# A change to a kernel

A Trainium2 kernel in raw Bass. Each change is traced through the code before it is run; then its result is given, and at the end why.

## The inputs

From the reference program:

~~~python
D_MODEL = 1024
BATCH = 1
SEQ = 256
DEPTH = 2
D_FF = 2816
FFN_HALF = 0.5
DN_HEAD_DIM = 128
DN_HEADS = D_MODEL // 128
DN_WIDTH = DN_HEADS * DN_HEAD_DIM
DN_CONV = 4
DN_CHUNK = 64
SB_HEAD_DIM = 128
SB_HEADS = D_MODEL // 128
SB_WIDTH = SB_HEADS * SB_HEAD_DIM
SB_BLOCK = 128
IN_SIZES = (3 * DN_WIDTH, DN_WIDTH, DN_HEADS, DN_HEADS, SB_WIDTH, SB_WIDTH, SB_WIDTH, D_MODEL, D_MODEL)
N_IN = 4 * DN_WIDTH + 2 * DN_HEADS + 3 * SB_WIDTH + 2 * D_MODEL
RMS_EPS = 1e-6
L2_EPS = 1e-6
HEAD_DIM = 64
MLA_HEADS = 6
MLA_NOPE = 64
MLA_ROPE = 32
MLA_V = 64
MLA_Q_RANK = 256
MLA_KV_RANK = 128
ROPE_THETA = 10000.0
MLA_Q_BLOCK = 128
MOBA_HEADS = 6
MOBA_BLOCK = 256
MOBA_TOPK = 3
MOBA_Q_CHUNK = 32
DIL_PATTERNS = ((128, 1), (512, 4), (2048, 16))
DIL_GROUP_HEADS = 4
DIL_HEADS = DIL_GROUP_HEADS * len(DIL_PATTERNS)
N_ALIBI = DIL_HEADS + MOBA_HEADS
N_BRANCHES = 3
NORM_EPS = 1e-6
NEG_INF = -1e30
MLA_IN = MLA_Q_RANK + MLA_KV_RANK + MLA_ROPE
MLA_OUT = MLA_HEADS * MLA_V
def setup_inputs(seed=0):
    out = dict(first_inputs(seed))
    for name, value in second_inputs(seed + 1).items():
        if name != "x":
            out[name + "_2"] = value
    return out
def setup_inputs(seed=0):
    import zlib
    import numpy as np
    out = dict(_drawn_inputs(seed))
    spreads = {}
    factors = {'ffn1_norm_2': 8.0,
     'mix_norm_2': 8.0,
     'q_norm_2': 8.0,
     'kv_norm_2': 8.0,
     'ffn2_norm_2': 8.0,
     'final_norm_2': 5.171}
    for name, (base, spread) in spreads.items():
        noise = np.random.default_rng([zlib.crc32(name.encode()), seed]).standard_normal(out[name].shape)
        drawn = base * np.exp(spread * noise) if base else spread * noise
        out[name] = jnp.asarray(drawn.astype(out[name].dtype))
    for name, factor in factors.items():
        out[name] = (out[name] * factor).astype(out[name].dtype)
    return out
~~~

## The kernel

This version passes the check below. Parts that the changes do not touch are left out, as marked.

~~~python
from contextlib import ExitStack
import numpy as np
import concourse.bass as bass
from concourse import mybir
F32 = mybir.dt.float32
F32R = mybir.dt.float32r
ACT = mybir.ActivationFunctionType
ALU = mybir.AluOpType
AX = mybir.AxisListType
ds = bass.ds
P = 128
D = 1024
# ... lines 13 to 24 left out
def const_table():
    j = np.arange(P)[:, None]
    i = np.arange(P)[None, :]
    parts = {
# ... lines 29 to 33 left out
        "neg_tri": -1.0 * (j >= i),
        "neg_ones": -np.ones((P, P)),
# ... lines 36 to 51 left out
    at, where = 0, {}
# ... lines 53 to 60 left out
    "q_norm_2", "w_uq_2", "kv_norm_2", "w_ukv_2", "w_br_mla_2", "w_br_moba_2", "w_br_dil_2", "w_out_2",
    "ffn2_norm_2", "ffn2_w_gate_2", "ffn2_w_up_2", "ffn2_w_down_2", "final_norm_2",
]
V_DN_OUT, V_SBQ, V_SBK, V_CONV = 0, 1, 2, 3
ROWS1 = V_CONV + 4 * 24
V_QN, V_KVN = 0, 2
ROWS2 = 3
BY_ROWS = ((0, 0), (0, 1), (1, 0), (1, 1))
BY_HALVES = ((0, 0), (1, 0), (0, 1), (1, 1))
MIX1 = ([("zr", 0), ("zr", 1), ("ba", 4096)] + [("k", 1024 + 256 * i) for i in range(4)] + [("q", 256 * i) for i in range(4)]
# ... lines 71 to 78 stand in the diff
        + [("gtr", (3872 + 1024 * b + 512 * n, h)) for n in range(2) for b in range(3) for h in range(2)])
OUT2 = [("brr", (n, h)) for n in range(2) for h in range(2)] + [("out", 0), ("out", 2), ("out", 4)] + [("out_half", 6), ("out_half", 7)]
def width(kind):
    return {"ba": KC * 16, "mvr": 4 * 416, "ckv": KC * 128, "uq": 2 * 576, "kv": 768, "out_half": D}.get(kind, ITEM)
def copies(kind):
    return {"g0": 2, "g1": 2, "b11": 2, "b21": 2, "mvr": 2, "brr": 2}.get(kind, 1)
START = RING
UNIT_PLAN = (("one", 0), ("one", 1), ("two", 2), ("one", 4), ("two", 5), ("one", 7), ("two", 8), ("one", 10))
ONES = [u for kind, u in UNIT_PLAN if kind == "one"]
TWOS = [u for kind, u in UNIT_PLAN if kind == "two"]
# ... lines 89 to 113 left out
class Phase:
    def __init__(self, base, loads, items, before):
        self.base, self.loads, self.items, self.before = base, list(loads), items, before
        self.slots, self.raws = split_slots(items), raw_slots(items)
    def former(self, j, of):
# ... lines 119 to 123 left out
    def freed(self, j):
        return max(self.base + (self.former(j, split_slots) + 1 + START), 1)
    def raw_freed(self, j):
        i = self.former(j, raw_slots)
        if i >= 0 and self.items[i][0] == "b21":
            u = self.items[i][1]
            i = self.items.index(("t3" if u == TWOS[0] else "b22", u))
# ... lines 131 to 154 left out
def build(nc, a, consts_dram, out_dram):
    where = const_table()[1]
    ncol = max(b for _, b in where.values())
    with ExitStack() as ctx:
        top = [(nc.sbuf_base + 63) // 64 * 64]
        def put(name, shape, dt=F32, at=None):
            here = top[0] if at is None else at
            t = nc.alloc_sbuf_tensor_at(name, [P] + shape, dt, offset=here)
            size = 4 * int(np.prod(shape))
            if at is None:
                top[0] = (here + size + 63) // 64 * 64
            assert here + size <= nc.sbuf_usable_end, (name, here + size, nc.sbuf_usable_end)
            return t
# ... lines 168 to 176 left out
        rstd = put("rstd", [NT])
        eps_col = put("eps_col", [4])
        dta = put("dt_alog", [2, LAYERS, HEADS])
        spare = put("spare", [START + 4])
        warm = put("warm", [1])
        zeros = put("zeros", [P], F32R)
        raw = [put(f"raw{s}", [ITEM]) for s in range(RING)]
        w_hi = [put(f"w_hi{s}", [ITEM], F32R) for s in range(RING)]
        w_lo = [put(f"w_lo{s}", [ITEM], F32R) for s in range(RING)]
        xn_at = top[0]
# ... lines 187 to 192 stand in the diff
        hid_lo = [put(f"hid_lo{u}", [2, T], F32R, at=shared + 10240 + 2048 * u) for u in range(2)]
        vrows = put("vrows", [4, P], at=shared + 14336)
        mix_hi = [put(f"x_mixed{i}_hi", [4, P], F32R, at=shared + 16384 + 2048 * i) for i in range(4)]
        mix_lo = [put(f"x_mixed{i}_lo", [4, P], F32R, at=shared + 24576 + 2048 * i) for i in range(4)]
        p1, p5, u2, u3 = (put(name, [512], at=shared + 32768 + 2048 * i)
                          for i, name in enumerate(("product1", "product5", "sum2", "sum3")))
        b12, b22, t14, t2 = (put(name, [ITEM], at=shared + 40960 + 8192 * i)
                             for i, name in enumerate(("block12", "block22", "sum_t1_t4", "sum_t2")))
        w_hi.append(put("w_hi3", [ITEM], F32R, at=shared + 73728))
        w_lo.append(put("w_lo3", [ITEM], F32R, at=shared + 81920))
# ... lines 203 to 206 left out
        C = {k: consts[:, lo:hi] for k, (lo, hi) in where.items()}
        ident, ones = C["ident"], C["ones"]
        bank = [ctx.enter_context(nc.psum_tensor(f"bank{b}", [P, 512], F32)) for b in range(8)]
        pair = [b[:, :].rearrange("p (c t) -> p c t", c=2) for b in bank]
        def sem(name):
            return ctx.enter_context(nc.semaphore(name))
# ... lines 213 to 230 left out
        s_lo = sem("item_lo")
# ... lines 232 to 234 left out
        s_used = sem("item_used")
# ... lines 236 to 273 left out
        def tok(c):
            return slice(P * c, P * c + P)
# ... lines 276 to 281 left out
        def cols(w, at, n=256):
# ... lines 283 to 285 left out
        def bring(sp, slot, dst, src, free=None):
            sp.lower_val(src.offset * 4)
            if free is not None:
                sp.wait_ge(s_lo, free)
            sp.dma_start(dst, src).then_inc(loaded[slot], 16)
# ... lines 291 to 302 left out
        def split_lo(dve, p, j):
            slot, kind = j % RING, p.items[j][0]
            dve.wait_ge(s_hi, p.base + (j + 1))
            dve.tensor_tensor(in_order(kind, slot, w_lo), as_loaded(kind, slot),
                              in_order(kind, slot, w_hi).bitcast(F32), ALU.subtract).then_inc(s_lo, 1)
        def split_lo_half(dve, p, j, h, done):
            slot, n = j % RING, width(p.items[j][0]) // 2
            s = slice(n * h, n * h + n)
            dve.wait_ge(s_hi, p.base + (j + 1))
            dve.tensor_tensor(w_lo[slot][:, s], raw[slot][:, s], w_hi[slot][:, s].bitcast(F32),
                              ALU.subtract).then_inc(done, 1)
        def product(pe, out, a_hi, a_lo, b_hi, b_lo, start, stop, check=False):
            pe.matmul(out, a_hi, b_hi, start=start, stop=False, skip_group_check=check)
            pe.matmul(out, a_hi, b_lo, start=False, stop=False, skip_group_check=check)
            return pe.matmul(out, a_lo, b_hi, start=False, stop=stop, skip_group_check=check)
# ... lines 318 to 359 left out
        def half(n):
            return slice(512 * n, 512 * n + 512)
        def turned_x(order, c):
            t, n = order[c]
            s = slice(4 * n, 4 * n + 4)
# ... lines 365 to 393 left out
        def first_gain_dve(dve, c):
            t, n = BY_HALVES[c]
            dve.wait_ge(s_xT, c + 1)
            dve.tensor_tensor(b4[2 * t + n], b4[2 * t + n], bc(C["first_gain"][:, 4 * n:4 * n + 4], P),
                              ALU.mult).then_inc(s_x0, 1)
        def low_dve(dve, q, c, order):
            src, hi, lo = turned_x(order, c)
            dve.wait_ge(s_xhi, 4 * q + (c + 1))
            dve.tensor_tensor(lo, src, hi.bitcast(F32), ALU.subtract).then_inc(s_xlo, 1)
        def high_act(act, q, c, order):
            src, hi, _ = turned_x(order, c)
# ... lines 405 to 408 left out
            act.activation(hi, src, ACT.Copy).then_inc(s_xhi, 1)
# ... lines 410 to 416 left out
        def turn_pe(pe, q, c, order):
            t, n = order[c]
            if q:
                pe.wait_ge(s_xg, 4 * (q - 1) + (c + 1))
                src = xg[:, c, :]
            else:
                pe.wait_ge(s_xpart[min(c, 2)], 16)
                src = x[:, t, half(n)]
            for k in range(4):
                mm = pe.transpose(b4[2 * t + n][:, k, :], src[:, P * k:P * k + P], ident)
# ... lines 427 to 449 left out
        def first_ffn_act(act, p):
            def second_item(h, done):
                s = slice(1024 * h, 1024 * h + 1024)
# ... lines 453 to 469 left out
            root_act(act, slice(0, NT))
            act.activation(warm[:, :], eps_col[:, 0:1], ACT.Silu)
        def first_ffn_dve(dve, p, update):
            def low(h, ready, count, done):
                dve.wait_ge(ready, count)
                dve.tensor_tensor(first_rows(w_lo, h), first_rows(raw, h), first_rows(w_hi, h).bitcast(F32),
                                  ALU.subtract).then_inc(done, 1)
            def second_item(h, ready, count, done):
                s = slice(1024 * h, 1024 * h + 1024)
                dve.wait_ge(ready, count)
                dve.tensor_tensor(w_lo[1][:, s], raw[1][:, s], w_hi[1][:, s].bitcast(F32), ALU.subtract).then_inc(done, 1)
# ... lines 481 to 500 left out
        def to_ffn_act(act, q, p):
# ... lines 502 to 509 left out
            root_act(act, slice(0, NT))
# ... lines 511 to 527 left out
        def from_mixer_act(act, q, p):
# ... lines 529 to 540 left out
            root_act(act, slice(0, NT))
        def from_mixer_dve(dve, q, p, update):
# ... lines 543 to 547 left out
            dve.tensor_tensor(first_rows(w_lo, 0), first_rows(raw, 0), first_rows(w_hi, 0).bitcast(F32),
                              ALU.subtract).then_inc(s_late_lo, 1)
# ... lines 550 to 571 left out
            pe.wait_ge(s_gains, 16 * n_gains)
            for b in range(4):
                n = ROWS1 if b < 2 else ROWS2
                mm = pe.transpose(bank[7][:, P * b:P * b + n], vrows[0:n, b, :], ident[0:n, 0:n])
            mm.then_inc(s_vT, 1)
        def vecs_dve(dve):
            dve.wait_ge(s_vT, 1)
            for b in range(4):
                n = ROWS1 if b < 2 else ROWS2
                ins = dve.tensor_copy(vecs[b // 2][:, b % 2, 0:n], bank[7][:, P * b:P * b + n])
# ... lines 582 to 587 stand in the diff
            act.wait_ge(s_x, 4 * q + (c + 1))
            act.activation(squared[:, t, half(n)], x[:, t, half(n)], ACT.Square,
                           accum_out=squares[:, c:c + 1]).then_inc(s_sq, 1)
            act.drain()
        def token_root_act(act, q, t):
            act.wait_ge(s_base, NT * (q // 3) + (t + 1))
            act.activation(root[:, t:t + 1], squares[:, 2 * t + 1:2 * t + 2], ACT.Sqrt, bias=mean_square[:, t:t + 1],
                           scale=1.0 / D).then_inc(s_root, 1)
        def to_mixer_act(act, q, p, high_of_rows):
            split_hi(act, p, 0)
# ... lines 598 to 646 left out
        def ffn_sp(sp, p, q, f, gain_row, gate_w, gate_at, up_w, up_at, down_w):
            if f:
                bring_gain(sp, p, gain_row)
            def block(dst, k, u, free, done, of=s_lo):
                at = dst[:, :].rearrange("p (k s n) -> p k s n", k=4, s=2)
                k = slice(4 * k, 4 * k + 4)
# ... lines 653 to 667 left out
            if f == 0:
                dst = raw[0][:, :].rearrange("p (k s n) -> p k s n", k=4, s=2)
                for k, signal in ((slice(0, 2), s_first), (slice(2, 4), loaded[0])):
# ... lines 671 to 707 left out
        def gate_done(f, u, t):
            return f * UNITS * 2 + HIDE_ORDER.index((u, t)) + 1
        def hide_done(f, u, t):
            return f * UNITS + [v for v, tt in HIDE_ORDER if tt == t].index(u) + 1
# ... lines 712 to 719 left out
        def count(kinds, f, u, kind):
            return len(kinds) * (len(TWOS) * f + TWOS.index(u)) + (kinds.index(kind) + 1)
        def mixed_count(f, i):
            return 4 * f + MIXED.index(i) + 1
        def ffn_pe(pe, p, q, f):
# ... lines 725 to 730 left out
            def bank_free(u, t):
                kind, before = UNIT_PLAN[UNIT_PLAN.index(("one", u)) - 1] if ("one", u) in UNIT_PLAN else ("one", u - 1)
# ... lines 733 to 900 left out
        def third_sum_pool(pool, gate_w, gate_at, up_w, up_at):
            u = TWOS[0]
            at = b12[:, :].rearrange("p (k s n) -> p k s n", k=4, s=2)
            lower = slice(4, 8)
# ... lines 905 to 910 left out
        def ffn_act(act, p, q, f):
            h0 = turned_before(f)
            def hi(kind, u):
                j = FFN_AT[kind, u]
                if kind in LOADED_ALONE:
                    src = {"t1": t14, "t2": t2, "b22": b22, "t3": b12, "t4": t14}[kind]
                    if kind == "b22":
                        act.wait_ge(s_block22, 32 * (len(TWOS) * f + TWOS.index(u) + 1))
# ... lines 919 to 922 left out
                else:
                    src = raw[p.raws[j]]
                    act.wait_ge(loaded[p.raws[j]], p.loaded(j))
                act.wait_ge(s_used, p.freed(j))
                act.activation(w_hi[p.slots[j]][:, :], src[:, :], ACT.Copy).then_inc(s_hi, 1)
            def gate(u, t, src, dst):
                act.activation(dst, src, ACT.Silu, scale=rstd[:, t:t + 1]).then_inc(s_gact, 1)
            def first_gate(u):
                act.wait_ge(s_gu, f * len(ONES) + ONES.index(u) + 1)
# ... lines 932 to 1011 left out
        def ffn_dve(dve, p, q, f):
            h0 = turned_before(f)
            def lo(kind, u):
                j = FFN_AT[kind, u]
                if kind in LOADED_ALONE:
                    src = {"t1": t14, "t2": t2, "b22": b22, "t3": b12, "t4": t14}[kind]
                else:
                    src = raw[p.raws[j]]
                dve.wait_ge(s_hi, p.base + (j + 1))
                dve.tensor_tensor(w_lo[p.slots[j]][:, :], src[:, :], w_hi[p.slots[j]][:, :].bitcast(F32),
                                  ALU.subtract).then_inc(s_lo, 1)
# ... lines 1023 to 1028 left out
            def lo_hidden_rows(t):
                dve.wait_ge(s_hhi, h0 + UNITS + t)
                dve.tensor_tensor(hid_lo[0][:, :, tok(t)], pair[6][:, :, tok(t)], hid_hi[0][:, :, tok(t)].bitcast(F32),
                                  ALU.subtract).then_inc(s_hlo, 1)
            def lo_hidden(u):
                par = u % 2
                dve.wait_ge(s_hhi, h0 + u + 1)
                dve.tensor_tensor(hid_lo[par][:, :, :], pair[6 + par], hid_hi[par][:, :, :].bitcast(F32),
                                  ALU.subtract).then_inc(s_hlo, 1)
            def blocks_loaded(u):
                return 32 * (len(TWOS) * f + TWOS.index(u) + 1)
# ... lines 1040 to 1065 left out
            def mixed_lo(i):
                dve.wait_ge(s_xsumhi, mixed_count(f, i))
                dve.tensor_tensor(mix_lo[i][:, :, :], mixed[i][:, :, :], mix_hi[i][:, :, :].bitcast(F32),
                                  ALU.subtract).then_inc(s_xsumlo, 1)
            def first_ones():
                x21 = p1[:, :].rearrange("p (k t) -> p k t", k=4)
                dve.wait_ge(s_xcopy, f + 1)
                mix(0, b4[3], x21, ALU.subtract)
                mix(2, x21, b4[0], ALU.subtract)
# ... lines 1075 to 1080 left out
                mix(3, mixed[1][:, :, :], b4[1], ALU.subtract)
# ... lines 1082 to 1122 left out
            def two(u):
# ... lines 1124 to 1132 left out
                dve.tensor_tensor(u2[:, :], bank[4][:, :], p1[:, :], ALU.subtract).then_inc(s_outs, 1)
# ... lines 1134 to 1136 left out
                dve.tensor_tensor(u2[:, :], u2[:, :], bank[5][:, :], ALU.subtract).then_inc(s_outs, 1)
                lo("g0", u + 2)
                used("t3", u)
                dve.tensor_tensor(u3[:, :], bank[4][:, :], p1[:, :], ALU.subtract).then_inc(s_outs, 1)
                dve.wait_ge(s_copied, count(COPIES, f, u, "p5"))
                dve.wait_ge(s_outs, count(OUTS, f, u, "u3"))
                dve.tensor_tensor(p5[:, :], u3[:, :], p5[:, :], ALU.subtract).then_inc(s_outs, 1)
                used("t4", u)
                dve.tensor_tensor(u3[:, :], bank[5][:, :], u3[:, :], ALU.subtract).then_inc(s_outs, 1)
# ... lines 1146 to 1216 left out
        outer = put("outer", [32 * 32], at=early + 8192)
        XdT = put("diag_inverse_t", [32, 32], at=early + 8192)
        Ti = put("inv", [NT, HEADS, 64], at=early)
        Ui = put("inv_t", [NT, HEADS, P], at=early + 4096)
        w0 = put("w0", [HEADS, P], at=shared + 57344)
        st1 = put("state1", [HEADS, P], at=shared + 61440)
        coupled = qT[:, :, 0:P]
        w1 = qT[:, :, 0:P]
        o_sq = [put(f"o_sq{c}", [HEADS, P], at=shared + 16384 + 4096 * c) for c in range(NT)]
# ... lines 1226 to 1231 stand in the diff
                        ("lnss", 8), ("ninv", 8), ("negc", 8), ("kend", 8), ("ssk", 8), ("ssq", 8), ("sso", 8),
                        ("rso", 8), ("alog_e", 8), ("egc", 8)):
            small[name] = put("sm_" + name, [2, n], at=small_at)
            small_at += 8 * n
        sb_ss = put("sb_sums", [4], at=small_at)
        sb_root = put("sb_root", [4], at=small_at + 32)
        sb_rn = put("sb_rnorm", [4], at=small_at + 64)
        ba_rows = put("ba_rows", [T], at=small_at + 128)
        ident_r = put("ident_r", [P], F32R, at=small_at + 128 + 1024)
# ... lines 1241 to 1279 left out
        s_oss = sem("o_sums")
        s_oroot = sem("o_root")
        s_on = sem("o_normed")
        s_oat = sem("o_turned")
        s_oalo = sem("oa_lower")
        s_sbsq = sem("sb_squares")
        s_sbss = sem("sb_sums")
        s_sbroot = sem("sb_root")
        s_sbt = sem("sb_turned")
        s_sbr = sem("sb_ready")
# ... lines 1290 to 1295 stand in the diff
        s_obhi = sem("ob_upper")
        s_oblo = sem("ob_lower")
        s_gsig = sem("gate_b_ready")
        s_pair = sem("pair_first_tokens")
        s_afirst = sem("branch_a_first_tokens")
        s_mt = sem("merged_turned")
        s_mg = sem("merged_ready")
        s_mhi = sem("merged_upper")
        s_mlo = sem("merged_lower")
        N1 = len(MIX1)
# ... lines 1306 to 1308 left out
        UNREAD1 = [MIX1.index(("svr", (at, 0))) for at in (6160, 6672)]
        READ_ACT = N1 - 1 - READ_DVE - 12 - len(UNREAD1)
        BY_PAIRS = ("gb", "b", "z", "ga")
        PAIRS = [j for j in range(N1) if KINDS1[j] in BY_PAIRS and MIX1[j][1][1] == 1]
        PAIR0 = PAIRS[0] - 1
        BANK_USERS = [j for j in range(PAIR0) if j - 1 not in UNREAD1]
        K0, BA0, Q0, V0 = (KINDS1.index(k) for k in ("k", "ba", "q", "v"))
        GB0, B0, GA0 = (KINDS1.index(k) for k in ("gb", "b", "ga"))
        SBQ, SBK, Z = ([j for j, k in enumerate(KINDS1) if k == kind] for kind in ("sbq", "sbk", "z"))
        SBV = [j + 1 for j in UNREAD1 for _ in range(2)]
        FIRST_COLUMNS = slice(3072, 3584)
# ... lines 1320 to 1327 left out
        def read_by(j):
# ... lines 1329 to 1332 left out
            return s_read, READ_ACT, sum(KINDS1[i] not in BY_DVE + BY_CONV for i in range(j + 1) if i not in UNREAD1)
        def bank1(j):
            return BANK_USERS.index(j if j in BANK_USERS else j - 1) % 2
        def wait_pair_bank(pe, l, j, t):
            if j > PAIR0:
                wait_read(pe, l, j - 2 + t)
            else:
                former = max(i for i in BANK_USERS if bank1(i) == t)
                wait_read(pe, l, former + (former in UNREAD1))
        def wait_first_tokens(engine, l, j):
            engine.wait_ge(s_pair, l * len(PAIRS) + (PAIRS.index(j) + 1))
        def wait_read(engine, l, j):
            signal, per_layer, count = read_by(j)
            engine.wait_ge(signal, l * per_layer + count)
        def bring_phase(sp, p, parts, before=None):
            for j, (kind, arg) in enumerate(p.items):
# ... lines 1349 to 1351 left out
                for dst, src in parts(kind, arg, raw[j % RING]):
                    bring(sp, j % RING, dst, src, free)
# ... lines 1354 to 1386 left out
        def store_l(sp, l, G):
            sp.wait_ge(s_la, l * 4 + (2 * G + 2))
            g = slice(4 * G, 4 * G + 4)
            sp.dma_start(l_dram.rearrange("p (c h) n -> p c h n", c=NT)[:, :, g, :], Mi[:, :, g, :]).then_inc(s_ld, 16)
        def load_blocks(sp, l):
            sp.wait_ge(s_ld, 32 * l + 32)
            sp.wait_ge(s_qd, l * 2 + 2)
            for b in range(4):
                s = slice(32 * b, 32 * b + 32)
                sp.dma_start(Ed[16 * b:16 * b + 16, :, :],
                             l_dram[s, :, s].rearrange("j s i -> s j i")).then_inc(s_blk, 16)
        def store_inverses(sp, l):
            sp.wait_ge(s_zero, 32)
            sp.wait_ge(s_solve, l * 2 + 1)
            for b in range(3):
                s, x_ = slice(32 * b, 32 * b + 32), slice(16 * b, 16 * b + 16)
# ... lines 1403 to 1405 left out
            for b in range(4):
                s, x_ = slice(32 * b, 32 * b + 32), slice(16 * b, 16 * b + 16)
                sp.dma_start(u_dram[s, :, s].rearrange("j s i -> s j i"), XdT[x_, :, :]).then_inc(s_indt, 16)
        def load_inverses(sp, l):
            sp.wait_ge(s_ind, 48 * l + 48)
            sp.dma_start(Ti[:, :, :, :].rearrange("p c h n -> p (c h) n"), t_dram).then_inc(s_inv, 16)
            sp.wait_ge(s_indt, 64 * l + 64)
            sp.dma_start(Ui[:, :, :, :].rearrange("p c h n -> p (c h) n"), u_dram).then_inc(s_invt, 16)
        def mixer1_pe(pe, pm, po, q, l):
            pe.wait_ge(s_rest, 16 * n_rest)
            first_tokens(pe, pm, q)
            for j in range(2, N1):
                kind, slot = KINDS1[j], j % RING
                if kind == "a":
# ... lines 1420 to 1426 stand in the diff
                if j == B0:
                    pe.wait_ge(s_oblo, l * 8 + 8)
                pe.wait_ge(s_lo, pm.base + (j + 1 + START))
                if kind == "ba":
                    mm = features(pe, slot, pair[bank1(j)][0:16, :, :], xn_hi, xn_lo, n=16, m=16)
                elif kind == "svr":
                    by_weight_rows(pe, slot, bank[bank1(j)][:, :], MIX1[j][1][1], 1)
                    mm = by_weight_rows(pe, slot, bank[2][:, :], MIX1[j][1][1], 0)
                elif kind in ("sbq", "sbk"):
                    mm = tokens(pe, slot, pair[bank1(j)], xn_hi, xn_lo)
# ... lines 1437 to 1449 left out
                if 2 <= j - Q0 <= 5:
                    turn_kq_pe(pe, l, 4 + j - Q0 - 2)
                if j == K0:
                    turn_ba_pe(pe, l)
                if j == K0 + 9:
                    delta_gates_pe(pe, l)
                if 0 <= j - SPREAD0 < 4:
                    spread_pe(pe, l, j - SPREAD0)
                if 0 <= j - VTURN0 < 4:
                    turn_v_pe(pe, l, j - VTURN0)
# ... lines 1460 to 1468 stand in the diff
                    if j == SBQ[r] + 1:
                        turn_sb_pe(pe, l, 2 * r)
                    if j == SBK[r] + 1:
                        turn_sb_pe(pe, l, 2 * r + 1)
                if j >= LEVEL0:
                    delta_pe(pe, l, j - LEVEL0)
            return out1_pe(pe, po, l)
        def turn_kq_pe(pe, l, n):
            src = (kT, qT)[n // 4]
# ... lines 1478 to 1481 left out
            for c in range(NT):
                for h in range(2):
                    mm = pe.transpose(b4[KQ_BANK[n % 2]][:, 2 * c + h, :], src[:, 2 * i + h, tok(c)], ident)
# ... lines 1485 to 1490 left out
        def delta_gates_pe(pe, l):
            pe.wait_ge(s_sm_d, l * 3 + 2)
            g = small["graw"][:, :, :]
            pe.matmul(bank[6][:, 0:16], C["triu"], g, start=True, stop=True)
# ... lines 1495 to 1537 left out
        def stick_bank(r, i):
            return bank[(6, 3)[r % 2] + i]
        def stick_scores_pe(pe, l, r):
# ... lines 1541 to 1543 left out
            else:
                pe.wait_ge(s_oblo, l * 8 + (2 * r - 2))
            for i in range(2):
                h, b = 2 * r + i, stick_bank(r, i)
                if l == 0 and r == 0:
                    pe.wait_ge(s_masks, 1)
                pe.matmul(b[:, :].rearrange("p (a n) -> p a n", a=4)[:, 0:3:2, :], ident_r[:, :],
                          over(neg_r[:, :], 2), start=True, stop=False, skip_group_check=True)
                pe.matmul(b[:, 0:256], sk_[:, h, 0:P], sq_[:, h, :], start=False, stop=False, skip_group_check=True)
                pe.matmul(b[:, 256:384], sk_[:, h, P:T], sq_[:, h, P:T], start=False, stop=False,
# ... lines 1554 to 1565 stand in the diff
            for i in range(2):
                h, b, w = 2 * r + i, stick_bank(r, i), sticks[r % 2][:, i, :]
                pe.wait_ge(s_w, l * 8 + (h + 1))
                v = sv[:, :, P * h:P * h + P]
                pe.matmul(b[:, 0:256], v[:, 0, :], w[:, 0:256], start=True, stop=False, skip_group_check=True)
                pe.matmul(b[:, 128:256], v[:, 1, :], w[:, 256:384], start=False, stop=True,
                          skip_group_check=True).then_inc(s_pv, 1)
        def small_blocks(b, m):
            return bank[b][:, :].rearrange("p (c h n) -> p c h n", c=512 // (HEADS * m), h=HEADS)
        def delta_pe(pe, l, step):
# ... lines 1576 to 1680 left out
        def mixer1_act(act, pm, po, q, l):
# ... lines 1682 to 1687 left out
            def take_pair(kind, column, t):
                n = (column - {"gb": 8208, "z": 3072, "ga": 7184}[kind]) // 512
                dst, func = {"gb": (gate_b, ACT.Copy), "z": (zs, ACT.Silu), "ga": (gate_a, ACT.Sigmoid)}[kind]
# ... lines 1691 to 1694 left out
                               ACT.Silu).then_inc(s_silu, 1)
            for j, (kind, arg) in enumerate(pm.items):
                if 3 <= j - K0 <= 6:
                    kq_squares_act(act, l, j - K0 - 3)
                if 3 <= j - Q0 <= 6:
                    kq_squares_act(act, l, 4 + j - Q0 - 3)
                if j == GATES_ACT:
                    delta_gates_act(act, l)
                if j == K0 + 13:
                    delta_decays_act(act, l)
# ... lines 1705 to 1714 stand in the diff
                    delta_act(act, l, j - LEVEL0 - 1)
                if kind in BY_PAIRS:
                    if arg[1]:
                        if kind != "b":
                            wait_first_tokens(act, l, j)
                            take_pair(kind, arg[0], 0)
                        act.wait_ge(s_used, pm.base + (j + 1 + START))
                        if kind != "b":
                            take_pair(kind, arg[0], 1)
                    b = None
# ... lines 1725 to 1727 left out
                if kind in ("k", "q", "v"):
                    i = [x for x in range(N1) if KINDS1[x] in "kqv"].index(j)
# ... lines 1730 to 1737 left out
                elif kind in ("sbq", "sbk"):
                    n = (SBQ if kind == "sbq" else SBK).index(j) * 2 + (kind == "sbk")
# ... lines 1740 to 1744 left out
                elif kind == "svr" and j not in UNREAD1:
                    at = 512 * UNREAD1.index(j - 1)
# ... lines 1747 to 1793 left out
                act.wait_ge(s_qd, l * 2 + 1)
            act.activation(egb[:, :, :], b4[2], ACT.Exp).then_inc(s_egb, 1)
        def stick_logs_act(act, l, r):
            both = sticks[r % 2]
            if r >= 2:
                act.wait_ge(s_pv, l * 8 + (2 * r - 2))
            for i in range(2):
                act.wait_ge(s_z, l * 8 + (2 * r + i + 1))
                act.activation(both[:, i, :], stick_bank(r, i)[:, 0:384], ACT.Abs)
            act.drain()
# ... lines 1804 to 1809 stand in the diff
                act.activation(sticks[r % 2][:, i, :], stick_bank(r, i)[:, 0:384], ACT.Exp).then_inc(s_w, 1)
        def stick_out_act(act, l, r):
            for i in range(2):
                h = 2 * r + i
                act.wait_ge(s_pv, l * 8 + (h + 1))
                act.activation(ob_hi[:, h, :], stick_bank(r, i)[:, 0:256], ACT.Copy).then_inc(s_obhi, 1)
        def delta_act(act, l, step):
            def wait_pe(n):
                act.wait_ge(s_dnp, l * 10 + n)
            def copy(dst, banks, done):
# ... lines 1820 to 1863 left out
        def mixer1_dve(dve, pm, po, q, l):
            dve.wait_ge(s_rest, 16 * n_rest)
            for j, (kind, arg) in enumerate(pm.items):
                if 0 <= j - PRODUCT0 - 1 < 4:
                    l_and_attention_dve(dve, l, j - PRODUCT0 - 1)
                if 3 <= j - K0 <= 6:
                    kq_sums_dve(dve, l, j - K0 - 3)
                if 3 <= j - Q0 <= 6:
                    kq_sums_dve(dve, l, 4 + j - Q0 - 3)
                if j - K0 in (6, 8, 10, 14):
                    delta_gates_dve(dve, l, j - K0)
# ... lines 1875 to 1881 stand in the diff
                    if j == SBK[r] + 2:
                        sb_ready_dve(dve, l, 2 * r + 1)
                for r in range(4):
                    if j == SBK[r] + 3:
                        stick_softplus_dve(dve, l, r)
                if j >= LEVEL0 + 1:
                    delta_dve(dve, l, j - LEVEL0 - 1)
                if j == GATES_ACT:
                    split_lo(dve, pm, j + 2)
                if kind in "kqv":
# ... lines 1892 to 1894 left out
                if kind in ("sbq", "sbk"):
                    n = (SBQ if kind == "sbq" else SBK).index(j) * 2 + (kind == "sbk")
                    sb_sums_dve(dve, l, n)
                if kind == "b" and arg[1]:
                    part_b = half(arg[0] // 512)
                    if j == B0 + 1:
                        dve.wait_ge(s_gsig, l + 1)
                    for t in range(NT):
                        if t == 0:
                            wait_first_tokens(dve, l, j)
                        else:
                            dve.wait_ge(s_used, pm.base + (j + 1 + START))
                        dve.tensor_tensor(gate_b[:, t, part_b], bank[t][:, :], gate_b[:, t, part_b],
# ... lines 1908 to 1913 stand in the diff
                    split_lo(dve, po, j + 3 - N1)
                if kind in ("sbq", "sbk"):
                    sb_scale_dve(dve, l, j, n)
            return out1_dve(dve, pm, po, l)
        def conv_weight(l, i, back, c):
            col = V_CONV + 24 * (3 - back) + (8, 0, 16)[i // 4] + 2 * (i % 4) + c
            return vecs[0][:, l, col:col + 1]
        def conv_dve(dve, l, j):
            i = [x for x in range(N1) if KINDS1[x] in "kqv"].index(j)
            src, acc = pair[bank1(j)], conv_acc[i % 2]
            dve.wait_ge(s_tap, l * 12 + (i + 1))
            for back in range(1, 4):
                for c in range(2):
                    ins = dve.scalar_tensor_tensor(
                        out=acc[:, c, back:T], in0=src[:, c, 0:T - back], scalar=conv_weight(l, i, back, c),
# ... lines 1929 to 1937 left out
        def delta_gates_dve(dve, l, j):
# ... lines 1939 to 1954 left out
            if j == 10:
# ... lines 1956 to 1960 left out
                dve.tensor_tensor(small["kend"][:, :, :], bank[6][:, 16:32].rearrange("p (c h) -> p c h", c=2),
                                  small["key"][:, :, :], ALU.subtract).then_inc(s_sm_d, 1)
# ... lines 1963 to 1965 left out
        def logs_dve(dve, l, p):
# ... lines 1967 to 1970 left out
            for h in range(4):
                ins = dve.scalar_tensor_tensor(out=De[p % 2][:, h, :], in0=b4[2][:, h, :],
                                               scalar=small["key"][:, c, 4 * G + h:4 * G + h + 1], in1=C["decay_mask"],
                                               op0=ALU.subtract, op1=ALU.add)
            ins.then_inc(s_dm, 1)
        def l_and_attention_dve(dve, l, p):
# ... lines 1977 to 1979 left out
            for i in range(2):
                o, h, d = key_products(p, i), slice(4 * G + 2 * i, 4 * G + 2 * i + 2), De[p % 2][:, 2 * i:2 * i + 2, :]
# ... lines 1982 to 2003 left out
            r, is_k = n // 2, n % 2
            dst = (sq_, sk_)[is_k][:, 2 * r:2 * r + 2, :]
            col = (V_SBQ, V_SBK)[is_k]
            dve.wait_ge(s_sbt, l * 8 + (n + 1))
            dve.tensor_scalar(dst, pair[5], vecs[0][:, l, col:col + 1], float(P) ** 0.5 if is_k else 1.0, ALU.mult,
                              ALU.mult).then_inc(s_sbr, 1)
        def stick_softplus_dve(dve, l, r):
            dve.wait_ge(s_ln, l * 4 + (r + 1))
            for i in range(2):
# ... lines 2013 to 2018 stand in the diff
                dve.wait_ge(s_obhi, l * 8 + (h + 1))
                dve.tensor_tensor(ob_lo[:, h, :], stick_bank(r, i)[:, 0:256], ob_hi[:, h, :].bitcast(F32),
                                  ALU.subtract).then_inc(s_oblo, 1)
        def delta_dve(dve, l, step):
            def wait_pe(n):
                dve.wait_ge(s_dnp, l * 10 + n)
            if step == 1:
                wait_pe(L5B)
                out = small_blocks(5, 32)
# ... lines 2028 to 2071 left out
            if step == 11:
                out_gain = vecs[0][:, l, V_DN_OUT:V_DN_OUT + 1]
                for i in range(4):
                    dve.wait_ge(s_oat, l * 2 + (i // 2 + 1))
                    src, s = pair[(6, 7, 2, 3)[i]], slice(2 * i, 2 * i + 2)
                    dve.tensor_scalar(oa_hi[:, s, :], src, out_gain, None, ALU.mult)
                    dve.drain()
                    dve.scalar_tensor_tensor(out=oa_lo[:, s, :], in0=src, scalar=out_gain,
                                             in1=oa_hi[:, s, :].bitcast(F32), op0=ALU.mult,
                                             op1=ALU.subtract).then_inc(s_oalo, 1)
        def out1_dve(dve, pm, po, l):
# ... lines 2083 to 2091 left out
            def merged_lo(n):
                for t in range(NT):
                    dve.wait_ge(s_mhi, l * 4 + (2 * n + t + 1))
                    s = slice(4 * n, 4 * n + 4)
                    dve.tensor_tensor(xn_lo[:, s, tok(t)], b4[4 + 2 * n + t], xn_hi[:, s, tok(t)].bitcast(F32),
                                      ALU.subtract).then_inc(s_mlo, 1)
# ... lines 2098 to 2114 left out
        def mixer1_pool(pool, l):
            for p in range(4):
# ... lines 2117 to 2120 left out
                pool.tensor_tensor(gt[p % 2][:, :, :], over(C["triu"], 4),
# ... lines 2122 to 2128 left out
        def solve_pool(pool, l):
# ... lines 2130 to 2136 left out
            for j in range(31):
# ... lines 2138 to 2143 left out
                ins = pool.tensor_tensor(below, below, t, ALU.subtract)
# ... lines 2145 to 2161 left out
        S = put("scores", [3, 384], at=shared + 79872)
# ... lines 2163 to 2211 left out
        MOB0, CKV, DIL0, UQ, UKV, GATE0 = (KINDS2.index(k) for k in ("mob", "ckv", "dil", "uq", "kv", "gtr"))
        DVR = KINDS2.index("dvr")
        UNREAD2 = (UQ, UKV, DVR)
        READ2 = N2 - len(UNREAD2)
        DVR_COLUMNS = slice(3360, 3872)
# ... lines 2217 to 2220 left out
        def wait_bank2(pe, l, j):
            if j == DVR + 1 or j >= GATE0:
                return
            former = max(i for i in range(j) if bank2(i) == bank2(j) and i not in UNREAD2)
            pe.wait_ge(s2_read, reads2(l, former))
# ... lines 2226 to 2314 left out
        def pair_values_pe(pe, l, p):
# ... lines 2316 to 2319 left out
            for e in range(2):
                pe.matmul(bank[7][64 * e:64 * e + 64, 0:T], v2[:, 0, v[e]:v[e] + 64], PT[:, e, 0:T], start=True,
                          stop=False, skip_group_check=True)
            for e in range(2):
                pe.matmul(bank[7][64 * e:64 * e + 64, P:T], v2[:, 1, v[e]:v[e] + 64], PT[:, e, T:384], start=False,
                          stop=True, skip_group_check=True).then_inc(s_G, 1)
# ... lines 2326 to 2346 left out
        def values_pe(pe, l, n):
            pe.wait_ge(s_L, l * 8 + n // 2)
            pe.wait_ge(s_F, l * 16 + (n + 2))
            for b in range(3):
                for t in range(NT):
                    for e in range(2):
                        v = units[n + e][1][b][2]
                        q = slice(P * t, T)
                        probs = probs_turned(n + e)[:, b, (slice(0, T), slice(T, 384))[t]]
                        mm = pe.matmul(bank[7][64 * e:64 * e + 64, q], v2[:, t, v:v + 64], probs,
                                       start=(b == 0 and t == 0), stop=(b == 2 and t == 1), skip_group_check=True)
# ... lines 2358 to 2364 left out
        def exp_act(act, l, n):
            for c, cut in enumerate((slice(0, P), slice(P, 384))):
# ... lines 2367 to 2390 left out
        def out_lo_dve(dve, l, n):
# ... lines 2392 to 2394 left out
            dve.tensor_tensor(lo[:, i, :], bank[7][:, 0:T], hi[:, i, :].bitcast(F32), ALU.subtract).then_inc(s_L, 1)
        def max_dve(dve, l, n):
# ... lines 2397 to 2400 left out
            for b, (_, _, _, table, slope) in enumerate(heads):
                dve.scalar_tensor_tensor(out=S[:, b0 + b, :], in0=C[table], scalar=float(slope),
                                         in1=bank[3 + b0 + b][:, 0:384], op0=ALU.mult, op1=ALU.add)
            dve.drain()
            for c, cut in enumerate((slice(0, P), slice(P, 384))):
# ... lines 2406 to 2412 left out
        def probs_dve(dve, l, n):
            if n < 12:
                dve.wait_ge(s_C, l * 16 + (n + 1))
                at = slice(2 * (n % 2), 2 * (n % 2) + 2)
                dve.reciprocal(rden[:, at], den[:, at])
                dve.drain()
            for c, cut in enumerate((slice(0, P), slice(P, 384))):
# ... lines 2420 to 2483 left out
        def project2(pe, kind, slot, b, half):
# ... lines 2485 to 2487 left out
            for kc in range(KC):
                if kind == "dv":
                    tk = slice(P * half, P * half + P)
# ... lines 2491 to 2508 left out
        def up_kv_pe(pe, l):
# ... lines 2510 to 2520 left out
            for t in range(NT):
                pe.wait_ge(s_upr, l * 8 + (t + 2))
                w = [x_[slot][:, 0:768].rearrange("p (h n) -> p h n", h=6)[:, :, 64:128] for x_ in (w_hi, w_lo)]
                tk = slice(P * t, P * t + P)
# ... lines 2525 to 2622 left out
        def mixer2_dve(dve, pm, po, q, l):
            for j, (kind, _) in enumerate(MIX2):
# ... lines 2625 to 2657 left out
                if j == CKV + 4:
                    dve.wait_ge(s_lhi, l + 1)
                    dve.tensor_tensor(c_lo[:, :, :], latent[:, :, :], c_hi[:, :, :].bitcast(F32),
                                      ALU.subtract).then_inc(s_llo, 1)
            return out2_dve(dve, po, l)
        HALVES_SWAPPED = [(i + 16) % 32 for i in range(32)]
        def rope_dve(dve, l, i):
# ... lines 2665 to 2668 left out
            m, rot = 1 if i == 0 else 2, slice(64, 96)
# ... lines 2670 to 2672 left out
            dve.tensor_tensor(turned[rot, 0:m, :], turned[rot, 0:m, :], over(C["sin"], m)[rot], ALU.mult)
            dve.tensor_tensor(t, t, over(C["cos"], m)[rot], ALU.mult)
# ... lines 2675 to 2736 left out
        def out2_dve(dve, po, l):
# ... lines 2738 to 2759 left out
            def merged_lo(n):
                for t in range(NT):
                    dve.wait_ge(s2_mhi, l * 4 + (2 * n + t + 1))
                    s = slice(4 * n, 4 * n + 4)
                    dve.tensor_tensor(xn_lo[:, s, tok(t)], b4[TURNED_BANK[n] + t], xn_hi[:, s, tok(t)].bitcast(F32),
                                      ALU.subtract).then_inc(s2_mlo, 1)
# ... lines 2766 to 2804 left out
        def bring_small(sp):
# ... lines 2806 to 2814 left out
            rest = slice(P + KC, where["causal"][0])
# ... lines 2816 to 2923 left out
            last_rstd(1)
            dve.drain()
            dve.scalar_tensor_tensor(out=xg[:, 3, :], in0=x[:, 1, half(1)], scalar=rstd[:, 1:2], in1=gain[:, half(1)],
                                     op0=ALU.mult, op1=ALU.mult).then_inc(s_y, 1)
        @block.gpsimd
        def _(pool):
            third_sum_pool(pool, *ffn_weights[0, 0](0)[0:4])
            pool.wait_ge(s_rest, 16 * n_rest)
            for l in range(LAYERS):
                mixer1_pool(pool, l)
# ... lines 2934 to 2940 stand in the diff
    drams = {n: nc.dram_tensor(n, v.shape, mybir.dt.from_np(v.dtype), kind="ExternalInput").ap()
             for n, v in arrays.items()}
    out = nc.dram_tensor("out_0", (1, T, D), F32, kind="ExternalOutput").ap()
    build(nc, {n: drams[f"in_{n}"] for n in INPUTS}, drams["in_consts"], out)
    return run_bass_kernel_spmd(nc, [arrays], core_ids=[0]).results[0]["out_0"]
~~~

## The check

Each version is built for the chip and then run in the instruction-level simulator with its race detector on. The run must end, and the outputs must be finite and agree with the reference within bounds. A version can fail by a data race, a semaphore race, a deadlock, NaN or inf, wrong values, a read of memory that it has not written, or a refusal by the build. The simulator fills memory that was never written with NaN and refuses most reads of bytes that still belong to an earlier tile. The race detector takes semaphore waits and drains, with what follows from them, as order. Queue order serves between TensorE's matmuls and transposes, except in the row-tile case below; on another engine it does not order a compute instruction's write after an earlier compute instruction's read, whatever the distance. It also counts as data races, when nothing orders them, two engines on one PSUM bank and 32-partition quadrant, reads included; two matmuls from different row tiles of one tiling mode into one bank and quadrant; and two Pool instructions in which different Q7 cores both read or both write the same 16 partitions, the cores being counted from each operand's start partition. A wait on an engine's compute instruction covers its earlier compute instructions. Most reads of SBUF or PSUM bytes last written under another tensor's name are refused, padding included.

## Change 1, to the kernel above

~~~diff
--- before.py
+++ after.py
@@ -71,8 +71,8 @@
         + [("v", 2048 + 256 * i) for i in range(4)]
         + [("sbq", 4112), ("sbk", 5136), ("sbq", 4368), ("sbk", 5392), ("svr", (6160, 0)), ("svr", (6160, 1)),
            ("sbq", 4624), ("sbk", 5648), ("sbq", 4880), ("sbk", 5904), ("svr", (6672, 0)), ("svr", (6672, 1))]
-        + [("gb", (8208 + 512 * n, h)) for n in range(2) for h in range(2)] + [("b", (512 * n, h)) for n in range(2) for h in range(2)]
-        + [("z", (3584, h)) for h in range(2)] + [("ga", (7184 + 512 * n, h)) for n in range(2) for h in range(2)] + [("a", (0, 0))])
+        + [("gb", (8208 + 512 * n, h)) for n in range(2) for h in range(2)] + [("z", (3584, h)) for h in range(2)]
+        + [("b", (512 * n, h)) for n in range(2) for h in range(2)] + [("ga", (7184 + 512 * n, h)) for n in range(2) for h in range(2)] + [("a", (0, 0))])
 OUT1 = [("a", (0, 1)), ("a", (512, 0)), ("a", (512, 1))] + [("out", 0), ("out", 2)] + [("out_half", i) for i in range(4, 8)]
 MIX2 = ([("mvr", 0), ("mvr", 1)] + [("mob", 416 + 256 * i) for i in range(3)] + [("cq", 0), ("ckv", 256)]
         + [("dilx" if i in (1, 4) else "dil", 1568 + 256 * i) for i in range(6)] + [("dv", 3104), ("uq", 0), ("kv", 0), ("dvr", 0), ("dvr", 1)]
@@ -187,6 +187,7 @@
         xn_hi = put("xn_hi", [KC, T], F32R)
         xn_lo = put("xn_lo", [KC, T], F32R)
         shared = top[0]
+        beyond = shared + 94208
         gate_act = put("gate_act", [NT, 256], at=shared)
         hidden = [put(f"hidden{u}", [NT, 256], at=shared + 2048 + 2048 * u) for u in range(2)]
         hid_hi = [put(f"hid_hi{u}", [2, T], F32R, at=shared + 6144 + 2048 * u) for u in range(2)]
@@ -582,6 +583,8 @@
             ins.then_inc(s_vecs, 1)
             dve.wait_ge(s_rest, 16 * n_rest)
             dve.tensor_copy(ident_r[:, :], ident)
+            dve.tensor_copy(tri_r[:, :], C["neg_tri"])
+            dve.tensor_copy(all_r[:, :], C["neg_ones"])
             dve.tensor_copy(neg_r[:, :], C["sb_neg"]).then_inc(s_masks, 1)
         def chunk_square_act(act, q, c):
             t, n = BY_ROWS[c]
@@ -1226,6 +1229,10 @@
         oa_hi = put("oa_hi", [KC, T], F32R, at=shared + 24576)
         oa_lo = put("oa_lo", [KC, T], F32R, at=shared + 32768)
         sticks = [put("stick0", [2, 384], at=gain_at), put("stick1", [2, 384], at=shared + 86016)]
+        soft_hi = put("soft_hi", [2, 384], F32R, at=beyond + 6144)
+        soft_lo = put("soft_lo", [2, 384], F32R, at=beyond + 9216)
+        tri_r = put("neg_tri_r", [P], F32R, at=beyond + 5120)
+        all_r = put("neg_ones_r", [P], F32R, at=beyond + 5632)
         small_at = shared + 89088
         small = {}
         for name, n in (("u", 16), ("absu", 16), ("softp", 16), ("graw", 8), ("gcum", 8), ("key", 8),
@@ -1290,6 +1297,8 @@
         s_z = sem("stick_scores")
         s_ln = sem("stick_logs")
         s_sp = sem("stick_softplus")
+        s_sphi = sem("stick_softplus_hi")
+        s_splo = sem("stick_softplus_lo")
         s_R = sem("stick_sums")
         s_w = sem("stick_weights")
         s_pv = sem("stick_out")
@@ -1420,7 +1429,8 @@
                     first_branch_a(pe, pm, l)
                     continue
                 if j in BANK_USERS:
-                    wait_read(pe, l, BANK_USERS[BANK_USERS.index(j) - 2])
+                    former = BANK_USERS[BANK_USERS.index(j) - 2]
+                    wait_read(pe, l, former + (former in UNREAD1))
                 if j == UNREAD1[0]:
                     pe.wait_ge(s_egb, l * 2 + 2)
                     pe.wait_ge(s_dm, l * 4 + 4)
@@ -1460,9 +1470,9 @@
                 if 0 <= j - PRODUCT0 < 4:
                     products_pe(pe, l, j - PRODUCT0)
                 for r in range(4):
+                    if j == SBK[r] + 6:
+                        stick_out_pe(pe, l, r)
                     if j == SBK[r] + 5:
-                        stick_out_pe(pe, l, r)
-                    if j == SBK[r] + 4:
                         stick_sums_pe(pe, l, r)
                     if j == SBK[r] + 2:
                         stick_scores_pe(pe, l, r)
@@ -1554,12 +1564,13 @@
                           skip_group_check=True).then_inc(s_z, 1)
         def stick_sums_pe(pe, l, r):
             for i in range(2):
-                b, w = stick_bank(r, i), sticks[r % 2][:, i, :]
-                pe.wait_ge(s_sp, l * 8 + (2 * r + i + 1))
-                for out, m, src in ((slice(0, 256), "neg_tri", w[:, 0:256]),
-                                    (slice(128, 256), "neg_ones", w[:, 256:384]),
-                                    (slice(256, 384), "neg_tri", w[:, 256:384])):
-                    mm = pe.matmul(b[:, out], C[m], src, start=False, stop=True, skip_group_check=True)
+                b = stick_bank(r, i)
+                if i == 0:
+                    pe.wait_ge(s_splo, l * 4 + (r + 1))
+                for half_ in (soft_hi, soft_lo):
+                    pe.matmul(b[:, 0:384], tri_r[:, :], half_[:, i, :], start=False, stop=True, skip_group_check=True)
+                    mm = pe.matmul(b[:, 128:256], all_r[:, :], half_[:, i, 256:384], start=False, stop=True,
+                                   skip_group_check=True)
                 mm.then_inc(s_R, 1)
         def stick_out_pe(pe, l, r):
             wait_read(pe, l, SBV[r])
@@ -1705,10 +1716,12 @@
                 if j - SPREAD0 - 1 in (1, 3):
                     row_decays_act(act, l, (j - SPREAD0 - 1) // 2)
                 for r in range(4):
+                    if j == SBK[r] + 7:
+                        stick_out_act(act, l, r)
                     if j == SBK[r] + 6:
-                        stick_out_act(act, l, r)
-                    if j == SBK[r] + 5:
                         stick_weights_act(act, l, r)
+                    if j == SBK[r] + 4:
+                        stick_halves_act(act, l, r)
                     if j == SBK[r] + 3:
                         stick_logs_act(act, l, r)
                 if j >= LEVEL0 + 1:
@@ -1804,6 +1817,11 @@
             act.activation(both[:, :, :], both[:, :, :], ACT.Exp, scale=-1.0)
             act.drain()
             act.activation(both[:, :, :], both[:, :, :], ACT.Ln, bias=eps_col[:, 2:3]).then_inc(s_ln, 1)
+        def stick_halves_act(act, l, r):
+            act.wait_ge(s_sp, l * 8 + (2 * r + 2))
+            if l or r:
+                act.wait_ge(s_R, l * 8 + 2 * r)
+            act.activation(soft_hi[:, :, :], sticks[r % 2][:, :, :], ACT.Copy).then_inc(s_sphi, 1)
         def stick_weights_act(act, l, r):
             for i in range(2):
                 act.wait_ge(s_R, l * 8 + (2 * r + i + 1))
@@ -1875,7 +1893,7 @@
                 if 0 <= j - VTURN0 - 1 < 4:
                     rhs_dve(dve, l, j - VTURN0 - 1)
                 for r in range(4):
-                    if j == SBK[r] + 6:
+                    if j == SBK[r] + 7:
                         stick_out_dve(dve, l, r)
                     if j == SBQ[r] + 2:
                         sb_ready_dve(dve, l, 2 * r)
@@ -1908,6 +1926,9 @@
                                           ALU.mult).then_inc(s_readv, 1)
                 if 1 <= j <= LATE and j != GATES_ACT:
                     split_lo(dve, pm, j + 2)
+                for r in range(4):
+                    if j == SBK[r] + 4:
+                        stick_halves_dve(dve, l, r)
                 if LATE <= j < N1 - 3:
                     split_lo(dve, pm, j + 3)
                 elif N1 - 3 <= j < N1 - 1:
@@ -2013,6 +2034,10 @@
                 w = sticks[r % 2][:, i, :]
                 dve.scalar_tensor_tensor(out=w, in0=stick_bank(r, i)[:, 0:384], scalar=0.0, in1=w,
                                          op0=ALU.max, op1=ALU.add).then_inc(s_sp, 1)
+        def stick_halves_dve(dve, l, r):
+            dve.wait_ge(s_sphi, l * 4 + (r + 1))
+            dve.tensor_tensor(soft_lo[:, :, :], sticks[r % 2][:, :, :], soft_hi[:, :, :].bitcast(F32),
+                              ALU.subtract).then_inc(s_splo, 1)
         def stick_out_dve(dve, l, r):
             for i in range(2):
                 h = 2 * r + i
@@ -2934,7 +2959,7 @@
 def kernel(**inputs):
     import concourse.bacc as bacc
     from concourse.bass_utils import run_bass_kernel_spmd
-    nc = bacc.Bacc("TRN2", target_bir_lowering=False, num_devices=1)
+    nc = bacc.Bacc("TRN2", target_bir_lowering=False, num_devices=1, dynamic_dma_scratch_size=4096)
     arrays = {f"in_{n}": np.ascontiguousarray(inputs[n]) for n in INPUTS}
     arrays["in_consts"], where = const_table()
     arrays["in_consts"][:, slice(*where["first_gain"])] = inputs["ffn1_norm"][0].reshape(KC, P).T
~~~

### Trace

1. The hunks in order.
- MIX1: the two "z" items move in front of the four "b" items.
- `beyond = shared + 94208`, a new SBUF base.
- `vecs_dve`: two copies fill `tri_r` and `all_r` before the copy that increments `s_masks`.
- New float32r tensors `soft_hi`, `soft_lo` ([2, 384]) and `tri_r`, `all_r` ([128]) above `beyond`.
- New semaphores `s_sphi` and `s_splo`.
- `mixer1_pe`: the bank wait moves one item on when `former` is in `UNREAD1`.
- PE schedule: sums at SBK[r]+5, out at +6.
- `stick_sums_pe`: float32r matmuls on `soft_hi`/`soft_lo`, waiting on `s_splo`.
- ACT schedule: halves at +4, weights at +6, out at +7.
- New `stick_halves_act`.
- DVE: out at +7, halves at +4.
- New `stick_halves_dve`.
- `dynamic_dma_scratch_size=4096`.

2. Indices. zr 0-1, ba 2, k 3-6, q 7-10, v 11-14. Then sbq 15, sbk 16, sbq 17, sbk 18, svr 19-20, sbq 21, sbk 22, sbq 23, sbk 24, svr 25-26, gb 27-30. The new order gives z 31-32, b 33-36, ga 37-40, a 41. SBK = [16, 18, 22, 24], UNREAD1 = [19, 25], SBV = [20, 20, 26, 26], PAIR0 = 27, and B0 moves from 31 to 33. BANK_USERS is 0..26 without 20 and 26.

3. Space, in bytes per partition. `tri_r` takes beyond+5120..5632, `all_r` 5632..6144, `soft_hi` 6144..9216 and `soft_lo` 9216..12288, with no overlap. The end is shared+106496. The scratch falls from 16 KiB to 4 KiB, which frees 12288 bytes, equal to the growth above `beyond`. The value of `shared` cannot be formed from the printed lines. The small tensors sum to n = 48 + 13×8 = 152, so they take 1216 bytes from 89088 to 90304. `ident_r` ends at 91968. The place of `neg_r` and the second mixer's tensors are left out. The Pool-issued loads in `third_sum_pool` are also left out, so their fit in the smaller scratch cannot be judged.

4. Timetable for r = 0..3.
- PE: scores at 18, 20, 24, 26; sums at 21, 23, 27, 29; out at 22, 24, 28, 30.
- ACT: logs at 19, 21, 25, 27; halves at 20, 22, 26, 28; weights at 22, 24, 28, 30; out at 23, 25, 29, 31.
- DVE: softplus at 19, 21, 25, 27; halves at 20, 22, 26, 28; out at 23, 25, 29, 31.
On PE the stick work follows the item's matmuls. On ACT it opens the trip. On DVE the halves follow `split_lo(j+2)`.

5. `soft_hi` and `soft_lo` are single buffers shared by all r. Is a rewrite ordered after PE's reads? For r = 1, `stick_halves_act` waits `s_R >= 2`, both increments of sums(0). For l = 1, r = 0 it waits `s_R >= 8`, the last sums of layer 0. The DVE write of `soft_lo` waits `s_sphi`, which follows that wait, and DVE's read of `soft_hi` precedes sums through `s_splo`. The counts agree: four increments of `s_sphi` and `s_splo` per layer, and `s_sp >= 2r+2` covers both i. The later write of `sticks` by weights(r) waits `s_R`, which follows `s_splo` and `s_sphi`.

6. Constants and values. `tri_r` and `all_r` are written before the instruction that increments `s_masks`, and scores(0) waits on it. The 384-column `tri_r` matmul merges the two former `neg_tri` matmuls over columns 0:256 and 256:384. The `all_r` matmul keeps output 128:256 from source 256:384. The parts hi and lo add up to the fp32 value, and -1 and 0 are exact.

7. The new bank wait. For j = 22, BANK_USERS holds 19, 21, 22 at positions 19, 20, 21, so former = 19 and the wait is for the read of item 20. That item wrote `bank[bank1(20)]`, the same bank as `bank1(19)`. ACT reads it at its trip 20, so the wait can be met.

8. Can scores(2) hang on `s_oblo`? At PE trip 24 the loop runs r = 1 out, then r = 2 scores, which waits `s_oblo >= 2r-2 = 2`. That count comes from DVE out(0) at DVE trip 23, which needs ACT out(0) at ACT trip 23, which needs PE out(0) at trip 22. PE item 24 needs `split_lo(24)`, issued at DVE trip 22 or earlier. Nothing points forward. Scores(3) at 26 needs DVE trip 25, ACT trip 25 and PE out(1) at 24, which also lies behind it.

9. Out(2) at PE trip 28 waits for the read of item 26 (ACT trip 26) and `s_w >= 5`, from ACT trip 28's opening. That needs sums(2) at PE trip 27, which needs DVE halves(2) at 26, ACT halves(2) at 26, softplus(2) at 25 and sums(1) at 23. All of these are earlier. ACT trip 22 runs weights(0), then halves(1); both need PE trip 21, and halves(1) also needs softplus(1) at DVE trip 21. ACT logs(2) at 25 waits `s_pv >= 2`, met at PE trip 22. Logs(3) at 27 needs PE trips 24 and 26.

10. Does the later halves step block the weight ring? PE item j needs the lo half from DVE trip j-2 or j-3. DVE halves(r) at +4 needs ACT trip +4, which needs PE scores at +2 and sums(r-1). For r = 1, DVE trip 22 needs PE trip 21, and PE item 21 needs DVE trip 19 at the latest. The position of `split_hi` within the ACT trip is left out. If it sits j+2 or j+3 ahead at the end of a trip, ACT trip 22's opening needs PE trip 21, whose hi half came from trip 19 or earlier.

11. B0. `pe.wait_ge(s_oblo, l * 8 + 8)` needs DVE out(3), now at trip 31. With the old B0 = 31 this would have been tight. At 33 it needs ACT trip 31 and PE trip 30 only. The wait on `s_gsig` is tied to `B0 + 1` and moves with it; the line that increments `s_gsig` is left out.

12. PSUM banks. `stick_bank` gives banks 6, 7 for even r and 3, 4 for odd r, now held one trip longer. `turn_sb_pe` uses bank 5 and the items before the last (`a`) use banks 0-2. Reuse by scores(r+2) is guarded by `s_oblo` (step 8). ACT halves and DVE halves touch no PSUM. The open point is `delta_pe`, from `j >= LEVEL0`. Its later steps use banks 5, 6, 7, 2 and 3 among others (`delta_dve` reads four of them through `pair[(6, 7, 2, 3)[i]]`). The last DVE read of banks 6 and 7 is now at trip 29, and of banks 3 and 4 at trip 31. `LEVEL0` and the body of `delta_pe` are left out, so it cannot be shown whether a delta matmul reaches those banks before the B0 wait.

13. The z items now write `zs` two... corrected: four trips earlier, at ACT trip 32 instead of 36. The address of `zs` is left out. If it overlays bytes still live for the stick or delta work, only the existing waits guard it. `wait_pair_bank` uses `j - 2 + t` and `read_by` counts by kind, and both follow the new order.

14. Weighing. No printed line shows a fault. The new buffers are ordered by semaphores, the counts match, and the schedule has no forward cycle. The riskiest new access is the ACT rewrite of the single `soft_hi` buffer, closed by `act.wait_ge(s_R, l * 8 + 2 * r)`. The remaining risk lies in unprinted code: delta banks, `zs` placement and the total space. The forecast is a pass.

Verdict before the run: it passes the check (chance of passing: 66 in 100).

### Result

The version passed the check. It also gave the right result on a Trainium2 chip.

## Why change 1 passed

A near version failed with a data race:

~~~text
PsumBankConflict: PSUM bank conflict (core 0): PE WRITE(bank1) and the earlier Activation READ(bank1) both use PSUM bank 1, partitions 0-31, and nothing orders them: the earlier instruction is Activation instruction #211 and engine PE is only synchronized with Activation instructions through #210.
Prior Instruction I-17061 : ACT Activation wait:S[item_used]>=66 out=[dt.float32@sb_v_113_set+1024:[[2048, 128], [1, 512]]] in=[dt.float32@bank1_set:[[512, 128], [1, 512]], 0, 1, 0] func=ActivationFunctionType.Copy 
[cut]
~~~

From that version to this one:

~~~diff
--- before.py
+++ after.py
@@ -1430,5 +1430,6 @@
                     continue
                 if j in BANK_USERS:
-                    wait_read(pe, l, BANK_USERS[BANK_USERS.index(j) - 2])
+                    former = BANK_USERS[BANK_USERS.index(j) - 2]
+                    wait_read(pe, l, former + (former in UNREAD1))
                 if j == UNREAD1[0]:
                     pe.wait_ge(s_egb, l * 2 + 2)
~~~

The fragile place is the reuse of projection banks 0 and 1 after a `svr` pair. Items 19 and 20 form one pair. Item 19 is unread, and item 20 writes the same bank, since `bank1(20)` falls back to `j - 1`: position 19, bank 1. ACT reads that bank only for item 20.

Item 22 (position 21, bank 1) writes it next. With `former` = 19, the old line waits on `read_by(19)`, whose sum skips `UNREAD1` and so stops short of item 20's read. `wait_read(pe, l, former + (former in UNREAD1))` waits for that read.

The message fits. `s_R`-style counts are not involved: `bank1` WRITE by PE meets an ACT Copy into `sb_v` that waits on `item_used`, and PE is synchronized one ACT instruction short (#210 against #211). The writer is cut off; it is likely item 22.

The rule is in the message, and the Trainium skill's "PSUM — Partial Sum Buffer" agrees: two engines on one bank and quadrant at the same time collide, and the colliding reads mostly return wrong data.

The old line stood in the passing kernel. There `stick_out_pe(0)` ran at trip 21 (SBK[0]+5) and opens with `wait_read(pe, l, SBV[r])`, SBV[0] = 20, ahead of item 22's matmuls. At +6 it runs after them.

The trace in hindsight. Step 7 decided it: it found former = 19, the shared bank and the wait on item 20's read. It tested only that the wait can be met. It did not see that moving `stick_out_pe` to +6 removed the former guard, and step 14 named `soft_hi` as the riskiest access instead.

Step 13 holds: "four trips earlier, at ACT trip 32 instead of 36" recounts as 36 to 32, and only the "two" that it abandoned was wrong.

Steps 3, 10, 11, 12 and 13 rested on left-out lines. The pass settles space, scratch size, delta banks and `zs` placement for the checker, and the chip run gave the right result.

To carry over. When a step of a hand-scheduled PE loop is moved to a later trip, list the waits it carried and check which later PSUM writes relied on them. Where two items share a bank and only the second is read, some wait before reuse must cover the second item's read.
